# A change to a kernel

A Trainium2 kernel in raw Bass. Each change is traced through the code before it is run; then its result is given, and at the end why.

## The inputs

From the reference program:

~~~python
D_MODEL = 1024
BATCH = 1
SEQ = 512
DEPTH = 2
CHUNK = 64
Q_BLOCK = 128
PLE_DIM = 256
MIX_WIDTH = D_MODEL // 2
POOL_WINDOWS = (2, 4, 8, 16)
POOL_GROUPS = len(POOL_WINDOWS)
POOL_GROUP_DIM = MIX_WIDTH // POOL_GROUPS
CONV_WIDTH = 3
ATTN_HEADS = 4
ATTN_HEAD_DIM = MIX_WIDTH // (2 * ATTN_HEADS)
ATTN_V_DIM = 2 * ATTN_HEAD_DIM
ATTN_QK_WIDTH = ATTN_HEADS * 2 * ATTN_HEAD_DIM
ATTN_V_WIDTH = ATTN_HEADS * ATTN_V_DIM
N_BRANCHES = 3
D_IN = 4 * MIX_WIDTH + 2 * ATTN_QK_WIDTH + ATTN_V_WIDTH + N_BRANCHES * D_MODEL
D_FF = 4 * D_MODEL
EPS = 1e-6
NEG_INF = -1e30
GRID_W = 64
CTX_LEN = 256
N_EVEN = (DEPTH + 1) // 2
N_ODD = DEPTH // 2
N_MOD = 6
D_FF_2 = 4 * D_MODEL
HEAD_DIM = D_MODEL // 16
MLA_HEADS = 8
MLA_NOPE = HEAD_DIM
MLA_ROPE = HEAD_DIM // 2
MLA_V = HEAD_DIM
MLA_Q_LORA = 3 * D_MODEL // 8
MLA_KV_LORA = D_MODEL // 4
GQA_HEADS = 8
GQA_KV_HEADS = 2
GQA_DIM = HEAD_DIM
ATTN_IN = sum(ATTN_PARTS)
MIX_WIDTH_2 = MLA_HEADS * MLA_V + GQA_HEADS * GQA_DIM
def setup_inputs(seed=0):
    out = dict(first_inputs(seed))
    for name, value in second_inputs(seed + 1).items():
        if name != "x":
            out[name + "_2"] = value
    return out
def setup_inputs(seed=0):
    import zlib
    import numpy as np
    out = dict(_drawn_inputs(seed))
    spreads = {}
    factors = {'lam_q1': 4.707,
     'lam_q2': 3.337,
     'norm_ple_g': 3.513,
     'ctx_2': 7.004,
     'norm2_g_2': 8.0,
     'a_q_a_g_2': 8.0,
     'a_w_q_b_2': 5.865,
     'a_kv_a_g_2': 8.0,
     'a_q_norm_g_2': 33.458,
     'a_k_norm_g_2': 32.538,
     'h_f_freq_2': 25.332,
     'final_g_2': 2.736,
     'h_w_in_2': 3.159,
     'h_conv_w_2': 3.365,
     'h_conv_b_2': 8.0,
     'h_f_w1_2': 3.28,
     'h_f_w2_2': 3.31,
     'h_f_b2_2': 3.405,
     'h_f_w3_2': 3.234,
     'h_f_b3_2': 7.055,
     'h_f_w4_2': 3.024,
     'h_skip_2': 8.0,
     'h_w_out_2': 3.19}
    for name, (base, spread) in spreads.items():
        noise = np.random.default_rng([zlib.crc32(name.encode()), seed]).standard_normal(out[name].shape)
        drawn = base * np.exp(spread * noise) if base else spread * noise
        out[name] = jnp.asarray(drawn.astype(out[name].dtype))
    for name, factor in factors.items():
        out[name] = (out[name] * factor).astype(out[name].dtype)
    return out
~~~

## The kernel

This version passes the check below. Parts that the changes do not touch are left out, as marked.

~~~python
import math
from contextlib import ExitStack
import numpy as np
import concourse.bass as bass
from concourse import mybir
F32 = mybir.dt.float32
FR = mybir.dt.float32r
ALU = mybir.AluOpType
ACT = mybir.ActivationFunctionType
AXX = mybir.AxisListType.X
S = 512
D = 1024
NC = 256
# ... lines 14 to 19 stand in the diff
    out = []
# ... lines 21 to 42 left out
    bd = np.zeros((128, 128))
# ... lines 44 to 64 left out
    row, col = (t // 64).astype(np.float32), (t % 64).astype(np.float32)
    def angles(nf, pos):
        iv = np.float32(10000.0) ** (-np.arange(nf, dtype=np.float32) / np.float32(nf))
# ... lines 68 to 83 left out
    hi, lo = math.log(1e-2) / 0.3, math.log(1e-2) / 1.5
# ... lines 85 to 102 left out
def loads():
    out = []
    def load(tag, done, *pieces, split=True):
        p = max(x[2] for x in pieces)
        n = sum(x[-1] for x in pieces)
        out.append((tag, pieces, p, n, split, done))
    def piece(name, l, r0, kt, c0, nc, p=128):
        return (name, l, p, r0, kt, c0, nc, kt * nc)
# ... lines 111 to 118 left out
    for l in range(2):
# ... lines 120 to 140 left out
        for j in range(4):
            load(("pg", l, j), ("sum", ("pg", l, 2 * j + 1)), piece("w_ple_gate", l, 0, 8, 256 * j, 256))
            if j % 2 == 0:
                load(("pj", l, j), ("pj_lo", (l, j)), piece("w_ple_proj", l, 0, 2, 256 * j, 512), split=False)
    A, B = "a_w_in_2", "a_w_kv_b_2"
# ... lines 146 to 155 stand in the diff
    for j in range(4):
        load(("aw", j), ("sum", ("aw", 2 * j + 1)), piece("a_w_out_2", 0, 0, 8, 256 * j, 256))
# ... lines 158 to 176 left out
        self.value, self.count, self.owner, self.bank, self.place = {}, {}, {}, {}, {}
        self.counted = False
class Lane:
    def __init__(self, name, book, eng=None, sems=None):
        self.name, self.book, self.eng, self.sems = name, book, eng, sems
        self.held, self.ins, self.sig, self.steps = {}, None, None, 0
# ... lines 183 to 185 left out
    def then_inc(self, sem, key, by=1):
# ... lines 187 to 196 left out
    def wait_ge(self, sem, key):
        if self.eng is None:
            return
        n, at = self.book.value[sem, key], SHARED.get(sem, sem)
        if self.held.get(at, 0) < n:
            self.eng.wait_ge(self.sems[at], n)
            self.held[at] = n
    def settle(self):
        if self.sig is None:
            self.steps += 1
            self.then_inc(self.name + "_step", self.steps)
        self.wait_ge(*self.sig)
    def matmul(self, out, w, x, start, stop):
        return self.put(self.eng and self.eng.matmul(out, w, x, start=start, stop=stop, skip_group_check=True))
    def transpose(self, out, in_, ident):
        return self.put(self.eng and self.eng.transpose(out, in_, ident))
    def activation(self, out, in_, func, **kw):
        return self.put(self.eng and self.eng.activation(out, in_, func, **kw))
    def tensor_tensor(self, out, a, b, op):
        return self.put(self.eng and self.eng.tensor_tensor(out, a, b, op))
    def tensor_scalar(self, out, a, s1, s2, op0, op1=None):
        if op1 is None:
            return self.put(self.eng and self.eng.tensor_scalar(out, a, s1, None, op0))
        return self.put(self.eng and self.eng.tensor_scalar(out, a, s1, s2, op0, op1))
    def stt(self, out, a, s, b, op0, op1, **kw):
        return self.put(self.eng and self.eng.scalar_tensor_tensor(out=out, in0=a, scalar=s, in1=b, op0=op0, op1=op1, **kw))
# ... lines 223 to 226 left out
    def reciprocal(self, out, in_):
        return self.put(self.eng and self.eng.reciprocal(out, in_))
# ... lines 229 to 236 left out
    def take(self, lane, *freed):
        i = self.n % len(self.places)
        for e in self.free[i]:
            lane.wait_ge(*e)
        self.free[i] = freed
        self.n += 1
        return self.places[i]
def allocate(nc, ctx):
    _, NP = param_columns()
    def sb(name, shape, dt=F32):
        return ctx.enter_context(nc.sbuf_tensor(name, shape, dt))
    def twice(name, other, shape):
# ... lines 249 to 251 left out
        return plain, sb(other, [shape[0], math.prod(shape[1:])], FR)
    FA, FB = twice("FA", "FB", [128, 14336])
# ... lines 254 to 265 stand in the diff
LQ, LK, LV, LM, LG = 0, 2048, 4096, 6144, 10240
# ... lines 267 to 269 left out
MUL, ADD, SUB, MAX = ALU.mult, ALU.add, ALU.subtract, ALU.max
BLOCKS1 = [(h, q) for h in range(4) for q in range(4)]
FILL_AT = {n: i for i, n in enumerate([n for n in range(16) if n % 4][:11])}
BLOCKS2 = [(h, q) for h in range(16) for q in range(4)]
# ... lines 274 to 279 left out
def build(nc, aps, bufs, ctx, plan, offset):
# ... lines 281 to 287 stand in the diff
    halves_of = [i for i, x in enumerate(plan) if x[4]]
    ring = [i for i in halves_of if plan[i][4] is True]
    place = {i: s for s, i in enumerate(ring)}
    def before(i):
        return place[i] if i in place else place[next(x for x in ring if x > i)]
    co, o = {}, 0
    for n, w in zip(CONSTS, CWIDTH):
        co[n] = CO[:, o:o + w]
        o += w
    ident, ones = co["ident"], co["ones"]
    def col(name, l, j=0, p=128):
        c = at[(name, l)] + j
        return PR[0:p, c:c + 1]
    def ps(key, n=512, p=128, o=0):
        b = book.bank[key] if book.counted else 0
        return PS[0:p, 512 * b + o:512 * b + o + n]
    def fa(o, n, p=128):
        return FA[0:p, o:o + n]
    def fat(o, k, n=512):
        return FA[:, o + k * n:o + (k + 1) * n]
    def sc(i, a=16, b=528, p=128):
        return SC[0:p, i, a:b]
    def scr(key, a=16, b=528, p=128):
        return sc(book.place[key] if book.counted else 0, a, b, p)
    def U(k):
        return (UH[:, k, :], UL[:, k, :])
    def R(k):
        return (RH[:, k, :], RL[:, k, :])
    UHf, ULf = UH[:, :, :].rearrange("p a b -> p (a b)"), UL[:, :, :].rearrange("p a b -> p (a b)")
    RHf, RLf = RH[:, :, :].rearrange("p a b -> p (a b)"), RL[:, :, :].rearrange("p a b -> p (a b)")
# ... lines 318 to 324 stand in the diff
    def pair(tag, o, n=128):
        if tag == ("cs",):
            return FB[:, CS + o:CS + o + n], FB[:, CS + 2048 + o:CS + 2048 + o + n]
# ... lines 328 to 334 stand in the diff
    Z, T = [PB[:, 1024:1536], SSQ, sc(2), sc(3)], [PB[:, 0:512], PB[:, 512:1024]]
# ... lines 336 to 338 left out
        return U(k) if n in IN_U else R(k)
# ... lines 340 to 354 left out
        return fa(KM, 512) if n in (2, 5) else SSQ
# ... lines 356 to 361 left out
    def u_made(n, k):
        return [("u_lo_g" if k % 2 and n < 6 else "u_lo", (n, k))]
# ... lines 364 to 370 left out
    def h_made(n, k):
# ... lines 372 to 381 left out
        if n == 9:
# ... lines 383 to 392 stand in the diff
        return lambda k: MOD[:, M - 2, 40 + k, 0:1]
    def tensor_program(p):
# ... lines 395 to 406 left out
        def release(*keys):
            for key in keys:
                spare.append(book.bank[key])
        def three(out, pair_w, pair_x, start, stop):
            (a, b), (x, y) = pair_w, pair_x
            p.matmul(out, a, x, start, False)
            p.matmul(out, a, y, False, False)
            return p.matmul(out, b, x, False, stop)
        def group(key, out, items):
            n = len(items)
            for i, (w, x, made) in enumerate(items):
                for e in made:
                    p.wait_ge(*e)
                three(out, w, x, i == 0, i == n - 1)
            p.then_inc("sum", key)
# ... lines 422 to 473 left out
        def spread(n):
            p.wait_ge("diag", n)
            p.matmul(ps(("ms", n)), ones, scr(("diag", n)), True, True).then_inc("sum", ("rsb", n))
# ... lines 477 to 506 left out
                        three(ps(key), pair(("cs",), 1024 * x + 256 * t4 + 128 * f), taps(x), t4 % 2 == 0, t4 % 2 == 1)
# ... lines 508 to 526 left out
                    p.matmul(ps(key), FB[0:64, HID + 512 + 128 * t4:HID + 640 + 128 * t4], w[0:64], False, True).then_inc("sum", key)
# ... lines 528 to 683 left out
        def head_sum(l, k):
# ... lines 685 to 687 left out
            p.matmul(ps(key), co["bd"], scr(("hn", l, k)), True, True).then_inc("sum", key)
        def context_sum():
            take(("ctx",), ("ms", "ctx"))
            p.wait_ge("c_sq", 0)
            for k in range(8):
                p.matmul(ps(("ctx",), NC), ones, fa(GQ + NC * k, NC), k == 0, k == 7)
            p.then_inc("sum", ("ctx",))
        def both(tag, key, o, stride=256):
# ... lines 696 to 704 stand in the diff
            for i, x in enumerate(squares):
                p.matmul(ps(("jb",) + key, width), lhs, x, i == 0, i == len(squares) - 1)
            p.then_inc("sum", ("jb",) + key)
        def turned(key, x, rows, rot, made):
            take(("rp",) + key, ("rp_s", key))
            for e in made:
                p.wait_ge(*e)
# ... lines 712 to 767 stand in the diff
                for k in range(8):
                    if t < 2:
                        h, lo = C(k)
                        x, made = (h[:, 128 * t:128 * t + 128], lo[:, 128 * t:128 * t + 128]), [("c_lo", k)]
                    else:
                        x = (UH[:, k, 128 * t - 256:128 * t - 128], UL[:, k, 128 * t - 256:128 * t - 128])
# ... lines 774 to 790 stand in the diff
# ... lines 791 to 794 left out
                        group(key, ps(key, w), [(pair(tag, 288 + 128 * k), pairf(768 * k + o, w), [("kv_lo", (i, k))]) for k in range(2)])
# ... lines 796 to 798 left out
                    group(key, ps(key, 512, 96), [(pair(tag, 96 * k, 96), pairf(1536 + 512 * k, 512), [("cq_lo", k)]) for k in range(3)])
# ... lines 800 to 906 left out
                        group(key, ps(key), [(pair(("cs",), 1024 * x + 256 * k + 128 * f), U(k), [("sg_lo", (s, k))])
                                             for k in (2 * par, 2 * par + 1)])
# ... lines 909 to 983 left out
    def scalar_program(a):
        done = [0]
        two = Turns([0, 1])
        def w_hi(tag, ahead=1):
            while done[0] < len(halves_of) and before(halves_of[done[0]]) <= place[index[tag]] + ahead:
                i = halves_of[done[0]]
                t = plan[i][0]
                a.wait_ge("raw%d" % (i % RAWS), t)
                if t == ("cs",):
                    a.wait_ge("sum", ("bv", 63))
# ... lines 994 to 1001 stand in the diff
            if n == 0:
                a.wait_ge("ld_par", 0)
            else:
                a.wait_ge("sum", X_LAST[n] if n != 3 or k < 4 else ("pr", 0, 7))
# ... lines 1006 to 1009 left out
            a.activation(X(n, k)[0], Hs[:, k, :], ACT.Copy, scale=gain(n, k)).then_inc("e_hi", (n, k))
# ... lines 1011 to 1033 left out
        def norm_root(n):
            a.wait_ge("ms", n)
            a.activation(NST, NST, ACT.Sqrt).then_inc("rt", n)
# ... lines 1037 to 1122 left out
                                a.activation(x, ps(("up", M, q, k)), ACT.Relu).then_inc("r_relu", (M, q, k))
# ... lines 1124 to 1141 left out
        def layer(l):
# ... lines 1143 to 1147 left out
            def head_root(k):
                a.wait_ge("hn_ms", (l, k))
                a.activation(scr(("hn", l, k)), scr(("hn", l, k)), ACT.Sqrt).then_inc("hn_rt", (l, k))
# ... lines 1151 to 1202 left out
                    a.activation(PB[:, b:b + nk], ps(("sc", l, i, x), nk), ACT.Exp, bias=st[:, 1:2], scale=0.125,
                                 accum_out=st[:, 2:3]).then_inc("p_exp", (l, i, x))
# ... lines 1205 to 1279 left out
            for j in range(4):
                w_hi(("pg", l, j))
                if j % 2 == 0:
                    a.wait_ge("raw%d" % (index["pj", l, j] % RAWS), ("pj", l, j))
                    if j:
                        a.wait_ge("sum", ("pr", l, 2 * j - 1))
                    a.activation(proj(1024, 1024)[0], whole(("pj", l, j)), ACT.Copy).then_inc("pj_hi", (l, j))
                for k in (2 * j, 2 * j + 1):
                    a.wait_ge("pg_x", (l, k))
# ... lines 1289 to 1294 stand in the diff
            if l == 0:
                for k in range(4, 8):
                    early_hi(3, k)
# ... lines 1298 to 1304 stand in the diff
            a.activation(out, src, ACT.Copy).then_inc("a_in", key)
        def second_attention():
            def job_square(key, srcs, outs, made):
                for e in made:
                    a.wait_ge(*e)
                for i, (x, y) in enumerate(zip(srcs, outs)):
                    a.activation(y, x, ACT.Square)
                a.then_inc("j_sq", key)
            def job_root(key, out, src):
                a.wait_ge("j_ms", key)
# ... lines 1315 to 1388 stand in the diff
                    w_hi(("hd", h))
                    for i, (o, w) in enumerate(((0, 256), (256, 512))):
                        a.wait_ge("sum", ("hk", h, i))
                        a.wait_ge("gk2", "kr")
                        if h >= 2:
                            a.wait_ge("sum", ("bs", 4 * (h - 1) - 1))
                        a.activation(FA[0:64, KM + 768 * x + o:KM + 768 * x + o + w], ps(("hk", h, i), w, 64), ACT.Copy).then_inc("hk", (h, i))
# ... lines 1396 to 1403 left out
            def b_exp(i):
                h, q = BLOCKS2[i]
                st = ST[:, i % 4, :]
                b = 1024 * (i % 2)
                a.wait_ge("b_max", i)
                if i == 0:
# ... lines 1410 to 1417 stand in the diff
                if i + 2 < 64:
                    b_exp(i + 2)
# ... lines 1420 to 1422 left out
                a.activation(fa(PT + 768 * (i % 4), 384), ps(("bt", i, 0), 384), ACT.Copy).then_inc("b_ev", i)
# ... lines 1424 to 1541 left out
        for l in range(2):
            a.wait_ge("sum", ("lam", l))
            x = XS[:, 16 + 6 * l:22 + 6 * l]
# ... lines 1545 to 1552 stand in the diff
        norm_hi(7, ("up", 2, 0, 1), lambda k: MOD[:, 0, 24 + k, 0:1])
# ... lines 1554 to 1563 left out
    def vector_program(v):
        done = [0]
        pairs = Turns([2, 3])
        def w_lo(tag, ahead=1):
            while done[0] < len(halves_of) and before(halves_of[done[0]]) <= place[index[tag]] + ahead:
                i = halves_of[done[0]]
                t = plan[i][0]
                h, lo = pair(t, 0, plan[i][3])
                v.wait_ge("w_hi", t)
                v.tensor_tensor(lo, whole(t), h.bitcast(F32), SUB).then_inc("w_lo", t)
                done[0] += 1
# ... lines 1575 to 1628 left out
        def add_h(event, key, src, k, gate=None):
# ... lines 1630 to 1725 left out
                                v.stt(sc(s), ps(("up", M, q, k)), 0.0, rstd(n), MAX, MUL).then_inc("r_x", (M, q, k))
                            else:
                                v.tensor_tensor(sc(s), ps(("up", M, q, k)), rstd(n), MUL).then_inc("r_x", (M, q, k))
# ... lines 1729 to 1731 left out
                            y = x if q == 0 and j == 0 else ps(("up", M, q, k))
# ... lines 1733 to 1764 left out
        def layer(l):
# ... lines 1766 to 1778 left out
            def head_norm(k):
                x = fat(LQ if k < 4 else LK, k % 4)
                w = scr(("hn", l, k))
                v.wait_ge("sum", ("hn", l, k))
                v.tensor_scalar(w, ps(("hn", l, k)), 1.0 / 64, EPS, MUL, ADD).then_inc("hn_ms", (l, k))
                v.wait_ge("hn_rt", (l, k))
                v.reciprocal(w, w)
                v.settle()
                v.stt(x, x, col("q_norm_g" if k < 4 else "k_norm_g", l), w, MUL, MUL).then_inc("qk_n", (l, k))
# ... lines 1788 to 1955 left out
            for j in range(4):
# ... lines 1957 to 1965 left out
                    v.tensor_tensor(sc(s), ps(("pg", l, k)), rstd(n + 2), MUL).then_inc("pg_x", (l, k))
                for k in (2 * j, 2 * j + 1):
                    x = scr(("pg", l, k))
                    v.wait_ge("g_t", (l, "pg", k))
                    v.wait_ge("sum", ("pr", l, k))
                    v.tensor_tensor(x, ps(("pr", l, k)), x, MUL).then_inc("pr_v", (l, k))
# ... lines 1972 to 1974 left out
                    if l == 0 and 1 <= k < 5:
# ... lines 1976 to 1981 stand in the diff
        def context_norm():
# ... lines 1983 to 1985 left out
            v.tensor_scalar(r, ps(("ctx",), NC), 1.0 / D, EPS, MUL, ADD).then_inc("ms", "ctx")
# ... lines 1987 to 1994 left out
        def context_low():
            for k in range(8):
                h, lo = C(k)
                v.wait_ge("c_hi", k)
                v.stt(lo, fa(PT + NC * k, NC), MOD[:, 0, k, 1:2], h.bitcast(F32), ADD, SUB).then_inc("c_lo", k)
        def second_attention():
            turns = Turns([0, 1])
            cos_sin = {"G": (fa(TG, 512), fa(TG + 512, 512)), "M": (fa(TM, 512, 96), fa(TM + 512, 512, 96))}
            def job_mean(key, out, width, count):
                v.wait_ge("sum", ("jb",) + key)
# ... lines 2005 to 2011 stand in the diff
                v.settle()
                for i in range(2):
                    s = book.place["kvw", m, i] = pairs.take(v, ("kv_lo", (m, i)))
                    v.stt(sc(s, 16, 16 + w), fa(PT + 768 * i + o, w), col("a_kv_a_g_2", 0, i), r, MUL, MUL).then_inc("kv_w", (m, i))
                for i in range(2):
# ... lines 2017 to 2033 stand in the diff
                v.settle()
                v.stt(r, r, -0.5, y, MUL, MUL)
# ... lines 2036 to 2042 stand in the diff
# ... lines 2043 to 2047 left out
            def gq_rope(k):
# ... lines 2049 to 2100 stand in the diff
                if part == 2:
# ... lines 2102 to 2105 left out
            def maximum(i):
                st = ST[:, i % 4, :]
# ... lines 2108 to 2115 stand in the diff
                v.reciprocal(st[:, 3:4], st[:, 2:3])
                v.settle()
                v.tensor_scalar(x, x, st[:, 3:4], None, MUL).then_inc("b_p", i)
# ... lines 2119 to 2264 left out
        for l in range(2):
            q, k = at[("lam_q1", l)], at[("lam_k1", l)]
            v.tensor_tensor(XS[:, 16 + 6 * l:18 + 6 * l], PR[:, q:q + 2], PR[:, k:k + 2], MUL).then_inc("lam_z", l)
        for k in range(8):
            early_low(0, k)
            if k == 0:
# ... lines 2271 to 2278 stand in the diff
        shift_sums(7)
# ... lines 2280 to 2294 left out
    def gpsimd_program(g):
# ... lines 2296 to 2301 left out
        def norm_low(n):
            for k in (1, 3, 5, 7):
                g.wait_ge("u_hi", (n, k))
                g.tensor_tensor(UL[:, k, :], scr(("u", n, k)), UH[:, k, :].bitcast(F32), SUB).then_inc("u_lo_g", (n, k))
        def ropes():
            def turned(key, x, table, made):
                g.wait_ge("ld_c2", 0)
                g.wait_ge(*made)
                g.wait_ge("sum", ("rp",) + key)
                g.tensor_tensor(x, x, table, MUL).then_inc("rp_c", key)
# ... lines 2312 to 2318 stand in the diff
            w, w_h, w_l = (fa(FEAT + 1088 * i, 1088) for i in range(3))
# ... lines 2320 to 2503 left out
    book.counted = True
# ... lines 2505 to 2521 left out
def kernel(**inputs):
# ... lines 2523 to 2544 left out
    cs = constants()
# ... lines 2546 to 2559 left out
    both = _np.concatenate([x["c_2"][0], x["c_ctx_2"].reshape(-1)])
# ... lines 2561 to 2563 left out
    plan = loads()
# ... lines 2565 to 2569 left out
    for off, (_, pieces, p, w, _, _) in zip(offset, plan):
        dst = wall[off:off + p * w].reshape(p, w)
        c = 0
        for name, l, pp, r0, kt, c0, ncol, width in pieces:
# ... lines 2574 to 2576 left out
            blk = a[r0:r0 + pp * kt, c0:c0 + ncol].reshape(kt, pp, ncol).transpose(1, 0, 2)
# ... lines 2578 to 2584 stand in the diff
    aps["spill"] = nc.dram_tensor("spill", [128, 8 * S], _mybir.dt.float32).ap()
    aps["kspec"] = nc.dram_tensor("kspec", [8, 128, 2048], _mybir.dt.float32).ap()
    ctx = ExitStack()
    bufs = allocate(nc, ctx)
# ... lines 2589 to 2592 left out
~~~

## The check

Each version is built for the chip and then run in the instruction-level simulator with its race detector on. The run must end, and the outputs must be finite and agree with the reference within bounds. A version can fail by a data race, a semaphore race, a deadlock, NaN or inf, wrong values, a read of memory that it has not written, or a refusal by the build. The simulator fills memory that was never written with NaN and refuses most reads of bytes that still belong to an earlier tile.

## Change 1, to the kernel above

~~~diff
--- before.py
+++ after.py
@@ -14,6 +14,7 @@
 EPS = 1e-6
 RAWN = 2048
 RAWS = 2
+PLACES = 3
 NEG = -1e30
 TWO_PI = 2.0 * math.pi
 def param_layout():
@@ -146,10 +147,10 @@
     load(("kv",), ("sum", ("kv", 1, 1)), piece(A, 0, 0, 8, 384, 256))
     load(("gk",), ("sum", ("kr", 1)), *[piece(A, 0, k * 128, 1, a, n) for k in range(8)
                                         for a, n in ((1184, 128), (1184, 64), (640, 32), (1184, 32))])
+    load(("gv",), ("sum", ("cq", 2)), *[piece(A, 0, k * 128, 1, a, 128) for k in range(8) for a in (256, 1312)])
     load(("cq",), ("sum", ("cq", 1)), piece(A, 0, 0, 8, 0, 256))
     for j in range(2):
         load(("gq", j), ("sum", ("gq", 2 * j + 1)), piece(A, 0, 0, 8, 672 + 256 * j, 256))
-    load(("gv",), ("sum", ("gv", 5)), *[piece(A, 0, k * 128, 1, a, 128) for k in range(8) for a in (256, 1312)])
     load(("vm",), ("sum", ("vm", 5)), *[piece(B, 0, 128 * k, 1, 128 * h + 64, 64) for k in range(2) for h in range(8)])
     for h in range(8):
         load(("hd", h), ("sum", ("hq", h)), piece("a_w_q_b_2", 0, 0, 3, 96 * h, 96), piece(B, 0, 0, 2, 128 * h, 128))
@@ -254,12 +255,12 @@
     Hs, HB = twice("Hs", "HB", [128, 8, S])
     return dict(
         FA=FA, FB=FB, Hs=Hs, HB=HB, UH=sb("UH", [128, 8, S], FR), UL=sb("UL", [128, 8, S], FR),
-        raw=sb("raw", [128, RAWS * RAWN]), wh=sb("wh", [128, RAWS * RAWN], FR),
-        wl=sb("wl", [128, RAWS * RAWN], FR),
+        raw=sb("raw", [128, RAWS * RAWN]), wh=sb("wh", [128, PLACES * RAWN], FR),
+        wl=sb("wl", [128, PLACES * RAWN], FR),
         RH=sb("RH", [128, 8, S], FR), RL=sb("RL", [128, 8, S], FR),
         SC=sb("SC", [128, 4, 528]), PB=sb("PB", [128, 2304]), PR=sb("PR", [128, NP]),
         CO=sb("CO", [128, sum(CWIDTH)]), ST=sb("ST", [128, 8, 8]), MOD=sb("MOD", [128, 2, 48, 2]),
-        MC=sb("MC", [128, 32]), XS=sb("XS", [128, 32]), SH=sb("SH", [128, 8, 2], FR),
+        RQ=sb("RQ", [128, 36]), MC=sb("MC", [128, 32]), XS=sb("XS", [128, 32]), SH=sb("SH", [128, 8, 2], FR),
         PS=ctx.enter_context(nc.psum_tensor("PS", [128, 8 * 512], F32)))
 VM, KG, GV, GQ, KM, QM, PT, TM = 0, 3072, 4608, 5376, 7424, 8960, 9984, 13056
 TG = QM
@@ -281,7 +282,7 @@
     at, _ = param_columns()
     Hs, UH, UL, raw, wh, wl, RH, RL, FA, SC, PB, PR, CO, ST, MOD, MC, XS, SH, PS = (bufs[n] for n in (
         "Hs", "UH", "UL", "raw", "wh", "wl", "RH", "RL", "FA", "SC", "PB", "PR", "CO", "ST", "MOD", "MC", "XS", "SH", "PS"))
-    FB, HB = bufs["FB"], bufs["HB"]
+    FB, HB, RQ = bufs["FB"], bufs["HB"], bufs["RQ"]
     wall = aps["wall"]
     book = Book()
     index = {x[0]: i for i, x in enumerate(plan)}
@@ -318,7 +319,7 @@
     def pairf(o, n):
         return (RHf[:, o:o + n], RLf[:, o:o + n])
     def C(k):
-        return pairf(2048 + NC * k, NC)
+        return UHf[:, NC * k:NC * k + NC], ULf[:, NC * k:NC * k + NC]
     def whole(tag):
         i = index[tag]
         return raw[0:plan[i][2], (i % RAWS) * RAWN:(i % RAWS) * RAWN + plan[i][3]]
@@ -328,7 +329,7 @@
         if tag == ("ct",):
             return HB[:, o:o + n], HB[:, 2048 + o:2048 + o + n]
         i = index[tag]
-        a = (place[i] % RAWS) * RAWN + o
+        a = (place[i] % PLACES) * RAWN + o
         return (wh[0:plan[i][2], a:a + n], wl[0:plan[i][2], a:a + n])
     SSQ = PB[:, 1792:2304]
     FQ = PB[:, 0:512]
@@ -383,10 +384,18 @@
             return ("h_ho", k)
         return ("h_dn", (2 if n == 8 else 3, 3, k))
     X_LAST = {1: ("ao", 0, 7), 2: ("up", 0, 3, 7), 3: ("dn", 0, 3, 7), 4: ("ao", 1, 7), 5: ("up", 1, 3, 7),
-              6: ("pr", 1, 7), 7: ("gv", 5), 8: ("up", 2, 3, 7), 9: ("iv", 3, 1, 3)}
-    JOB = {("k", 0): 2048, ("k", 1): 0, ("q", 0): 1024, ("q", 1): 2048, ("q", 2): 0, ("q", 3): 1024}
+              6: ("gv", 1), 7: ("gv", 5), 8: ("up", 2, 3, 7), 9: ("iv", 3, 1, 3)}
+    JOB = {("k", 0): (1536, 1792, 256), ("k", 1): (2048, 2560, 512)}
     def job_tile(key):
-        return fa(VM + JOB[key], 512), fa(VM + JOB[key] + 512, 512)
+        r, y, w = JOB[key]
+        return fa(VM + r, w), fa(VM + y, w)
+    def latent_tile(m, i=0):
+        return fa(VM + (256 * i if m == 0 else 512 + 512 * i), (256, 512)[m])
+    def query_square(key):
+        return fa(PT + 1536 + 512 * (key[1] % 3), 512)
+    NQ = MOD[:, 1, 0:36, 1]
+    def query_root(h, q):
+        return 32 + q if h < 8 else 8 * ((h - 8) // 2) + 2 * q + h % 2
     def gate_of(M):
         if M < 2:
             return None
@@ -696,9 +705,6 @@
             p.wait_ge("w_lo", tag)
             take(key + (0,), ("a_in", key + (0,)))
             group(key + (0,), ps(key + (0,), NC), [(pair(tag, stride * k + o), C(k), [("c_lo", k)]) for k in range(8)])
-        def both_u(tag, key, o, stride=256):
-            take(key + (1,), ("a_in", key + (1,)))
-            group(key + (1,), ps(key + (1,)), [(pair(tag, stride * k + o), U(k), u_made(6, k)) for k in range(8)])
         def job_sum(key, lhs, width, squares):
             take(("jb",) + key, ("j_ms", key))
             p.wait_ge("j_sq", key)
@@ -712,56 +718,12 @@
             p.matmul(ps(("rp",) + key, 512, rows), co[rot][0:rows, 0:rows], x, True, True).then_inc("sum", ("rp",) + key)
         def second_attention():
             kv, gk = ("kv",), ("gk",)
-            for i in range(2):
-                both(kv, ("kv", i), 128 * i)
-                if i == 0:
-                    square_sums(6)
-            both(gk, ("gk",), 0)
-            spread(6)
-            both(gk, ("kr",), 128)
-            for i in range(2):
-                both_u(kv, ("kv", i), 128 * i)
             def latent_sum(m):
                 w = (256, 512)[m]
-                job_sum(("l", m), ones, w, [fa(VM + 1024 * m + 512 * i, w) for i in range(2)])
-            latent_sum(0)
-            both_u(gk, ("gk",), 0)
-            both_u(gk, ("kr",), 128)
-            p.wait_ge("w_lo", ("cq",))
-            for m in range(2):
-                key = ("cq", m)
-                take(key, ("a_in", key))
-                group(key, ps(key), [(pair(("cq",), 256 * k + 128 * m), U(k), u_made(6, k)) for k in range(8)])
-                if m == 0:
-                    latent_sum(1)
-            def gq(k):
-                if k % 2 == 0:
-                    p.wait_ge("w_lo", ("gq", k // 2))
-                take(("gq", k), ("a_in", ("gq", k)))
-                group(("gq", k), ps(("gq", k)), [(pair(("gq", k // 2), 256 * i + 128 * (k % 2)), U(i), u_made(6, i)) for i in range(8)])
+                job_sum(("l", m), ones, w, [latent_tile(m, i) for i in range(2)])
             def head_job(key):
-                width = 256 if key == ("k", 0) else 512
-                job_sum(key, co["bd"], width, [job_tile(key)[0][:, 0:width]])
-            def gq_turn(k):
-                turned(("q", k), fat(GQ, k), 128, "rotG", [("j_x", ("q", k)), ("ld_c2", 0)])
-            gq(0)
-            head_job(("k", 0))
-            head_job(("k", 1))
-            turned(("kr",), fa(KM + 256, 512, 96), 96, "rotM", [("a_in", ("kr", 1)), ("ld_c2", 0)])
-            gq(1)
-            head_job(("q", 0))
-            turned(("gk",), fa(KG + 256, 512), 128, "rotG", [("j_x", ("k", 1)), ("ld_c2", 0)])
-            gq(2)
-            head_job(("q", 1))
-            gq(3)
-            gq_turn(0)
-            head_job(("q", 2))
-            p.wait_ge("w_lo", ("gv",))
-            take(("cq", 2), ("a_in", ("cq", 2)))
-            group(("cq", 2), ps(("cq", 2)), [(pair(("gv",), 256 * k), U(k), u_made(6, k)) for k in range(8)])
-            head_job(("q", 3))
-            gq_turn(1)
-            for t in range(6):
+                job_sum(key, co["bd"], JOB[key][2], [job_tile(key)[1]])
+            def gv(t):
                 key = ("gv", t)
                 take(key, ("a_in", key))
                 items = []
@@ -774,17 +736,87 @@
                         made = u_made(6, k)
                     items.append((x, pair(("gv",), 256 * k + 128), made))
                 group(key, ps(key, 128), items)
-                if t == 0:
-                    gq_turn(2)
-                if t == 2:
-                    gq_turn(3)
-            job_sum(("c",), ones, 512, [fa(VM + 512 * i, 512) for i in range(3)])
-            p.wait_ge("w_lo", ("vm",))
-            for t in range(6):
+            def cq(m):
+                key, tag, o = ("cq", m), *((("gv",), 0) if m == 2 else (("cq",), 128 * m))
+                p.wait_ge("w_lo", tag)
+                take(key, ("cq_lo", m), ("j_sq", ("c", m)))
+                group(key, ps(key), [(pair(tag, 256 * k + o), U(k), u_made(6, k)) for k in range(8)])
+            def gq(k):
+                if k % 2 == 0:
+                    p.wait_ge("w_lo", ("gq", k // 2))
+                take(("gq", k), ("j_sq", ("q", k)))
+                group(("gq", k), ps(("gq", k)), [(pair(("gq", k // 2), 256 * i + 128 * (k % 2)), U(i), u_made(6, i)) for i in range(8)])
+            def gq_turn(k):
+                turned(("q", k), fat(GQ, k), 128, "rotG", [("a_in", ("gq", k)), ("ld_c2", 0)])
+            def latent_query_sums():
+                for m in range(3):
+                    p.wait_ge("j_sq", ("c", m))
+                for i in range(4):
+                    for m in range(3):
+                        p.matmul(ps(("rq",), 1, o=32 + i), query_square(("c", m))[:, 128 * i:128 * i + 128], ones[:, 0:1], m == 0, m == 2)
+                p.then_inc("sum", ("cs",))
+            def query_sums(k):
+                p.wait_ge("j_sq", ("q", k))
+                for i in range(4):
+                    p.matmul(ps(("rq",), 2, o=8 * k + 2 * i), query_square(("q", k))[:, 128 * i:128 * i + 128], co["bd"][:, 0:128:64], True, True)
+                p.then_inc("sum", ("rq", k))
+            def vm(t):
                 key = ("vm", t)
                 take(key, ("a_in", key))
                 group(key, ps(key), [(pairf(768 * k + 128 * t, 128), pair(("vm",), 512 * k, 512),
                                       [("kv_lo", (0, k)), ("kv_lo", (1, k))]) for k in range(2)])
+            both(kv, ("kv", 0), 0)
+            square_sums(6)
+            both(kv, ("kv", 1), 128)
+            both(gk, ("gk",), 0)
+            spread(6)
+            both(gk, ("kr",), 128)
+            p.wait_ge("w_lo", ("gv",))
+            for t in range(2):
+                gv(t)
+            latent_sum(0)
+            head_job(("k", 0))
+            jobs = [(kv, ("kv", 0, 1), 0), (kv, ("kv", 1, 1), 128), (gk, ("gk", 1), 0), (gk, ("kr", 1), 128)]
+            for tag, key, o in jobs:
+                take(key, ("a_in", key))
+            for k in range(8):
+                for e in u_made(6, k):
+                    p.wait_ge(*e)
+                for tag, key, o in jobs:
+                    three(ps(key), pair(tag, 256 * k + o), U(k), k == 0, k == 7)
+                    if k == 7:
+                        p.then_inc("sum", key)
+            gv(2)
+            gv(3)
+            latent_sum(1)
+            gv(4)
+            gv(5)
+            head_job(("k", 1))
+            turned(("kr",), fa(KM + 256, 512, 96), 96, "rotM", [("a_in", ("kr", 1)), ("ld_c2", 0)])
+            cq(2)
+            cq(0)
+            turned(("gk",), fa(KG + 256, 512), 128, "rotG", [("j_x", ("k", 1)), ("ld_c2", 0)])
+            cq(1)
+            take(("rq",), ("rq_ms", 0), held=True)
+            gq(0)
+            latent_query_sums()
+            gq(1)
+            gq_turn(0)
+            query_sums(0)
+            gq(2)
+            gq_turn(1)
+            query_sums(1)
+            gq(3)
+            gq_turn(2)
+            query_sums(2)
+            p.wait_ge("w_lo", ("vm",))
+            for t in range(3):
+                vm(t)
+            gq_turn(3)
+            query_sums(3)
+            release(("rq",))
+            for t in range(3, 6):
+                vm(t)
             def head(h, part):
                 x, tag = h % 2, ("hd", h)
                 if part == 0:
@@ -994,8 +1026,8 @@
                 elif t == ("ct",):
                     a.wait_ge("spill", 0)
                     a.wait_ge("u_w", (8, 7))
-                elif place[i] >= RAWS:
-                    a.wait_ge(*plan[ring[place[i] - RAWS]][5])
+                elif place[i] >= PLACES:
+                    a.wait_ge(*plan[ring[place[i] - PLACES]][5])
                 a.activation(pair(t, 0, plan[i][3])[0], whole(t), ACT.Copy).then_inc("w_hi", t)
                 done[0] += 1
         def early_hi(n, k):
@@ -1289,6 +1321,8 @@
                     a.activation(scr(("pg", l, k)), scr(("pg", l, k)), ACT.Sigmoid).then_inc("g_t", (l, "pg", k))
                 for k in (2 * j, 2 * j + 1):
                     stream(n + 3, k)
+                if l == 1 and j == 2:
+                    context_hi()
                 if l == 1 and j == 1:
                     a.wait_ge("ms", "ctx")
                     a.activation(fa(PT + 2048, 256), fa(PT + 2048, 256), ACT.Sqrt).then_inc("rt", "ctx")
@@ -1298,7 +1332,7 @@
         def context_hi():
             for k in range(8):
                 a.wait_ge("c_w", k)
-                a.wait_ge("sum", ("pg", 1, 7))
+                a.wait_ge("sum", ("dn", 1, 3, 7))
                 a.activation(C(k)[0], fa(PT + NC * k, NC), ACT.Identity, bias=MOD[:, 0, k, 1:2]).then_inc("c_hi", k)
         def evict(key, out, src):
             a.wait_ge("sum", key)
@@ -1315,74 +1349,74 @@
                 a.activation(out, src, ACT.Sqrt).then_inc("j_rt", key)
             def latent_square(m):
                 o, w = ((0, 256), (256, 512))[m]
-                job_square(("l", m), [fa(PT + 768 * i + o, w) for i in range(2)], [fa(VM + 1024 * m + 512 * i, w) for i in range(2)],
+                job_square(("l", m), [fa(PT + 768 * i + o, w) for i in range(2)], [latent_tile(m, i) for i in range(2)],
                            [("a_in", ("kv", 0, m)), ("a_in", ("kv", 1, m))])
+            def latent_root(m):
+                job_root(("l", m), latent_tile(m), latent_tile(m))
             def latent_hi(m):
                 o, w = ((0, 256), (256, 512))[m]
-                job_root(("l", m), fa(VM + 1024 * m, w), fa(VM + 1024 * m, w))
                 for i in range(2):
                     a.wait_ge("kv_w", (m, i))
                     a.activation(pairf(768 * i + o, w)[0], scr(("kvw", m, i), 16, 16 + w), ACT.Copy).then_inc("kv_hi", (m, i))
-            for i in range(2):
-                evict(("kv", i, 0), fa(PT + 768 * i, 256), ps(("kv", i, 0), 256))
-                if i == 0:
-                    norm_root(6)
+            def head_square(m):
+                job_square(("k", m), [(fa(KG, 256), fa(KG + 256, 512))[m]], [job_tile(("k", m))[1]], [("a_in", ("gk", m))])
+            def head_root(m):
+                r, y = job_tile(("k", m))
+                job_root(("k", m), y, r)
+            def gv(t):
+                evict(("gv", t), fa(GV + 128 * t, 128), ps(("gv", t), 128))
+            def cq(m):
+                a.wait_ge("sum", ("cq", m))
+                a.activation(pairf(1536 + 512 * m, 512)[0], ps(("cq", m)), ACT.Copy, scale=col("a_q_a_g_2", 0, m)).then_inc("cq_hi", m)
+                a.activation(query_square(("c", m)), ps(("cq", m)), ACT.Square).then_inc("j_sq", ("c", m))
+            def gq(k):
+                a.wait_ge("sum", ("gq", k))
+                a.activation(fat(GQ, k), ps(("gq", k)), ACT.Copy, scale=col("a_q_norm_g_2", 0)).then_inc("a_in", ("gq", k))
+                a.wait_ge("sum", ("rq", 0) if k == 3 else ("cs",))
+                a.activation(query_square(("q", k)), ps(("gq", k)), ACT.Square).then_inc("j_sq", ("q", k))
+            evict(("kv", 0, 0), fa(PT, 256), ps(("kv", 0, 0), 256))
+            norm_root(6)
+            evict(("kv", 1, 0), fa(PT + 768, 256), ps(("kv", 1, 0), 256))
             evict(("gk", 0), fa(KG, 256), ps(("gk", 0), 256))
+            a.wait_ge("pg_x", (1, 7))
             evict(("kr", 0), fa(KM, 256, 96), ps(("kr", 0), 256, 96))
             latent_square(0)
+            head_square(0)
+            gv(0)
+            gv(1)
             norm_hi(6, None, lambda k: MOD[:, 0, k, 0:1])
+            head_root(0)
+            latent_root(0)
+            latent_hi(0)
+            w_hi(("gv",))
             for i in range(2):
                 evict(("kv", i, 1), fa(PT + 768 * i + 256, 512), ps(("kv", i, 1)))
             latent_square(1)
-            latent_hi(0)
-            w_hi(("gk",))
             evict(("gk", 1), fa(KG + 256, 512), ps(("gk", 1)))
+            head_square(1)
             evict(("kr", 1), fa(KM + 256, 512, 96), ps(("kr", 1), 512, 96))
+            gv(2)
+            gv(3)
             w_hi(("cq",))
-            for m in range(2):
-                evict(("cq", m), fa(PT + 1536 + 512 * m, 512), ps(("cq", m)))
+            latent_root(1)
+            gv(4)
+            gv(5)
             latent_hi(1)
-            def head_square(key):
-                if key[0] == "k":
-                    x, made = (fa(KG, 256), fa(KG + 256, 512))[key[1]], ("a_in", ("gk", key[1]))
-                else:
-                    x, made = fat(GQ, key[1]), ("a_in", ("gq", key[1]))
-                w = 256 if key == ("k", 0) else 512
-                before = {("k", 0): None, ("k", 1): ("kv_lo", (0, 1)), ("q", 0): ("kv_lo", (1, 1)), ("q", 1): ("j_x", ("k", 0)),
-                          ("q", 2): ("j_x", ("k", 1)), ("q", 3): ("j_x", ("q", 0))}[key]
-                job_square(key, [x], [job_tile(key)[0][:, 0:w]], [made] + ([before] if before else []))
-            def head_root(key):
-                w = 256 if key == ("k", 0) else 512
-                v, y = job_tile(key)
-                job_root(key, y[:, 0:w], v[:, 0:w])
-            for m in range(2):
-                head_square(("k", m))
-            for k in range(4):
-                if k % 2 == 0:
-                    w_hi(("gq", k // 2))
-                evict(("gq", k), fat(GQ, k), ps(("gq", k)))
-                if k == 0:
-                    head_root(("k", 0))
-                    head_root(("k", 1))
-                else:
-                    head_root(("q", k - 1))
-                head_square(("q", k))
-            w_hi(("gv",))
-            evict(("cq", 2), fa(PT + 1536 + 1024, 512), ps(("cq", 2)))
-            head_root(("q", 3))
-            job_square(("c",), [fa(PT + 1536 + 512 * i, 512) for i in range(3)], [fa(VM + 512 * i, 512) for i in range(3)],
-                       [("a_in", ("cq", 2)), ("j_x", ("q", 2)), ("j_x", ("q", 3))])
+            head_root(1)
+            cq(2)
+            w_hi(("gq", 0))
+            cq(0)
+            cq(1)
+            gq(0)
+            w_hi(("gq", 1))
+            for k in range(1, 4):
+                gq(k)
+            w_hi(("vm",))
             for t in range(6):
-                evict(("gv", t), fa(GV + 128 * t, 128), ps(("gv", t), 128))
-            w_hi(("vm",))
-            job_root(("c",), fa(VM, 512), fa(VM, 512))
-            for k in range(3):
-                a.wait_ge("cq_w", k)
-                a.wait_ge("sum", ("gv", 5))
-                a.activation(pairf(1536 + 512 * k, 512)[0], scr(("cqw", k)), ACT.Copy).then_inc("cq_hi", k)
-            for t in range(6):
-                a.wait_ge("cq_lo", 2)
+                a.wait_ge("j_x", ("k", 1))
                 evict(("vm", t), fat(VM, t), ps(("vm", t)))
+            a.wait_ge("rq_ms", 0)
+            a.activation(RQ[:, :], RQ[:, :], ACT.Sqrt).then_inc("rq_rt", 0)
             def head(h, part):
                 x = h % 2
                 if part == 0:
@@ -1410,8 +1444,9 @@
                     a.wait_ge("u_w", (6, 7))
                 if i >= 3:
                     a.wait_ge("sum", ("bt", i - 3, 1))
+                c = query_root(h, q)
                 a.activation(PB[:, 768 * (i % 3):768 * (i % 3) + 768], PS[:, b:b + 768], ACT.Exp, bias=st[:, 1:2],
-                             scale=(1.0 / math.sqrt(96.0) if h < 8 else 0.125), accum_out=st[:, 2:3]).then_inc("b_exp", i)
+                             scale=RQ[:, c:c + 1], accum_out=st[:, 2:3]).then_inc("b_exp", i)
             for i in range(2):
                 b_exp(i)
             for i in range(64):
@@ -1545,8 +1580,7 @@
             a.activation(x[:, 2:4], ps(("lam", l), 2), ACT.Exp).then_inc("lam_e", l)
         for l in range(2):
             layer(l)
-        w_hi(("kv",))
-        context_hi()
+        w_hi(("kv",), 2)
         second_attention()
         w_hi(("up", 2, 0, 0))
         norm_root(7)
@@ -1976,6 +2010,8 @@
                         early_low(3, k - 1)
                 if l == 1 and j == 1:
                     context_norm()
+                if l == 1 and j == 2:
+                    context_low()
             if l == 0:
                 for k in range(4, 8):
                     early_low(3, k)
@@ -2005,7 +2041,7 @@
                 v.tensor_scalar(out, ps(("jb",) + key, width), 1.0 / count, EPS, MUL, ADD).then_inc("j_ms", key)
             def latent(m):
                 o, w = ((0, 256), (256, 512))[m]
-                r = fa(VM + 1024 * m, w)
+                r = latent_tile(m)
                 job_mean(("l", m), r, w, 256)
                 v.wait_ge("j_rt", ("l", m))
                 v.reciprocal(r, r)
@@ -2017,17 +2053,12 @@
                     h, lo = pairf(768 * i + o, w)
                     v.wait_ge("kv_hi", (m, i))
                     v.tensor_tensor(lo, scr(("kvw", m, i), 16, 16 + w), h.bitcast(F32), SUB).then_inc("kv_lo", (m, i))
-            def job_tiles(key):
-                w = 256 if key == ("k", 0) else 512
-                r, y = (t[:, 0:w] for t in job_tile(key))
-                x = (fa(KG, 256), fa(KG + 256, 512))[key[1]] if key[0] == "k" else fat(GQ, key[1])
-                return w, r, y, x
-            def head_mean(key):
-                w, r, y, x = job_tiles(key)
-                job_mean(key, r, w, 64)
-            def head_norm(key):
-                w, r, y, x = job_tiles(key)
-                v.wait_ge("j_rt", key)
+            def head_mean(m):
+                job_mean(("k", m), job_tile(("k", m))[0], JOB["k", m][2], 64)
+            def head_norm(m):
+                r, y = job_tile(("k", m))
+                x = (fa(KG, 256), fa(KG + 256, 512))[m]
+                v.wait_ge("j_rt", ("k", m))
                 v.reciprocal(y, y)
                 v.settle()
                 v.tensor_tensor(r, r, y, MUL)
@@ -2036,7 +2067,24 @@
                 v.settle()
                 v.stt(r, r, 1.5, y, ADD, MUL)
                 v.settle()
-                v.stt(x, x, col("a_%s_norm_g_2" % key[0], 0), r, MUL, MUL).then_inc("j_x", key)
+                v.stt(x, x, col("a_k_norm_g_2", 0), r, MUL, MUL).then_inc("j_x", ("k", m))
+            def cq_low(m):
+                h, lo = pairf(1536 + 512 * m, 512)
+                v.wait_ge("cq_hi", m)
+                v.stt(lo, ps(("cq", m)), col("a_q_a_g_2", 0, m), h.bitcast(F32), MUL, SUB).then_inc("cq_lo", m)
+            def query_roots():
+                v.wait_ge("sum", ("cs",))
+                v.wait_ge("sum", ("rq", 3))
+                v.tensor_scalar(RQ[:, 0:32], ps(("rq",), 32), 1.0 / 64, EPS, MUL, ADD)
+                v.tensor_scalar(RQ[:, 32:36], ps(("rq",), 4, o=32), 1.0 / 384, EPS, MUL, ADD).then_inc("rq_ms", 0)
+                v.wait_ge("rq_rt", 0)
+                v.reciprocal(RQ[:, :], RQ[:, :])
+                v.settle()
+                v.tensor_scalar(RQ[:, 0:32], RQ[:, 0:32], 0.125, None, MUL)
+                v.tensor_scalar(RQ[:, 32:36], RQ[:, 32:36], 1.0 / math.sqrt(96.0), None, MUL)
+                v.settle()
+                v.tensor_scalar(NQ, RQ[:, :], -1.0, None, MUL)
+                v.settle()
             def rope(key, x, p, table):
                 s = turns.take(v, ("rp", key))
                 v.wait_ge("ld_c2", 0)
@@ -2049,52 +2097,31 @@
                 rope(("q", k), fat(GQ, k), 128, "G")
             norm(6)
             gains(7)
+            head_mean(0)
             latent(0)
-            w_lo(("gk",))
+            w_lo(("gv",))
+            head_norm(0)
             w_lo(("cq",))
             latent(1)
-            w_lo(("gq", 0))
-            head_mean(("k", 0))
-            head_mean(("k", 1))
-            head_norm(("k", 0))
-            head_norm(("k", 1))
+            head_mean(1)
+            head_norm(1)
             rope(("kr",), fa(KM + 256, 512, 96), 96, "M")
             v.settle()
             v.tensor_copy(FA[64:96, KM + 768:KM + 1536], FA[64:96, KM:KM + 768]).then_inc("gk2", "kr")
-            head_mean(("q", 0))
-            head_norm(("q", 0))
-            w_lo(("gq", 1))
+            w_lo(("gq", 0))
+            cq_low(2)
+            cq_low(0)
             rope(("gk",), fa(KG + 256, 512), 128, "G")
             v.settle()
             v.tensor_copy(FA[0:64, KG + 768:KG + 1536], FA[64:128, KG:KG + 768]).then_inc("gk2", 0)
             v.tensor_copy(FA[64:128, KG + 768:KG + 1536], FA[0:64, KG:KG + 768]).then_inc("gk2", 1)
-            head_mean(("q", 1))
-            head_norm(("q", 1))
-            gq_rope(0)
-            head_mean(("q", 2))
-            head_norm(("q", 2))
-            w_lo(("gv",))
-            head_mean(("q", 3))
-            head_norm(("q", 3))
-            gq_rope(1)
-            gq_rope(2)
+            cq_low(1)
+            w_lo(("gq", 1))
+            for k in range(3):
+                gq_rope(k)
+            w_lo(("vm",))
             gq_rope(3)
-            w_lo(("vm",))
-            r = fa(VM, 512)
-            job_mean(("c",), r, 512, 384)
-            v.wait_ge("j_rt", ("c",))
-            v.reciprocal(r, r)
-            v.settle()
-            def latent_low(k):
-                h, lo = pairf(1536 + 512 * k, 512)
-                v.wait_ge("cq_hi", k)
-                v.tensor_tensor(lo, scr(("cqw", k)), h.bitcast(F32), SUB).then_inc("cq_lo", k)
-            for k in range(3):
-                s = book.place["cqw", k] = pairs.take(v, ("cq_lo", k))
-                v.stt(sc(s), fa(PT + 1536 + 512 * k, 512), col("a_q_a_g_2", 0, k), r, MUL, MUL).then_inc("cq_w", k)
-                if k:
-                    latent_low(k - 1)
-            latent_low(2)
+            query_roots()
             def head(h, part):
                 if part == 0:
                     w_lo(("hd", h))
@@ -2108,8 +2135,8 @@
                 v.wait_ge("sum", ("bs", i))
                 v.reduce_max(st[:, 0:1], PS[:, 1024 * (i % 2):1024 * (i % 2) + 768])
                 v.settle()
-                v.tensor_scalar(st[:, 1:2], st[:, 0:1], -1.0 / math.sqrt(96.0) if BLOCKS2[i][0] < 8 else -0.125, None,
-                                MUL).then_inc("b_max", i)
+                c = query_root(*BLOCKS2[i])
+                v.tensor_scalar(st[:, 1:2], st[:, 0:1], NQ[:, c:c + 1], None, MUL).then_inc("b_max", i)
             def weights(i):
                 st, x = ST[:, i % 4, :], PB[:, 768 * (i % 3):768 * (i % 3) + 768]
                 v.wait_ge("b_exp", i)
@@ -2271,8 +2298,7 @@
                 w_lo(("qk", 0, 0), 0)
         for l in range(2):
             layer(l)
-        w_lo(("kv",))
-        context_low()
+        w_lo(("kv",), 2)
         gains(6)
         second_attention()
         w_lo(("up", 2, 0, 0))
@@ -2312,7 +2338,7 @@
             turned(("kr",), fa(KM + 256, 512, 96), fa(TM, 512, 96), ("a_in", ("kr", 1)))
             turned(("gk",), fa(KG + 256, 512), fa(TG, 512), ("j_x", ("k", 1)))
             for k in range(4):
-                turned(("q", k), fat(GQ, k), fa(TG, 512), ("j_x", ("q", k)))
+                turned(("q", k), fat(GQ, k), fa(TG, 512), ("a_in", ("gq", k)))
             for h in range(8):
                 turned(("h", h), fa(QM + 512 * (h % 2), 512, 96), fa(TM, 512, 96), ("hq", h))
         def features():
@@ -2578,7 +2604,7 @@
             dst[:pp, c:c + width] = blk.reshape(pp, width)
             c += width
     arrays["wall"] = wall
-    nc = _bacc.Bacc("TRN2", target_bir_lowering=False, num_devices=1)
+    nc = _bacc.Bacc("TRN2", target_bir_lowering=False, num_devices=1, dynamic_dma_scratch_size=1024)
     aps = {n: nc.dram_tensor("in_" + n, list(a.shape), _mybir.dt.float32, kind="ExternalInput").ap()
            for n, a in arrays.items()}
     aps["out"] = nc.dram_tensor("outT", [D, S], _mybir.dt.float32, kind="ExternalOutput").ap()
~~~

### Trace

1. Hunks in order.
- `PLACES = 3`; the `gv` load moves before `cq`, and its done event becomes `("cq", 2)`.
- `wh`, `wl` grow to 3 x 2048 columns; `RQ` [128, 36] is new.
- `C(k)` moves from R to the flat first four rows of U; `pair` indexes by `% PLACES`.
- `X_LAST[6]`, `JOB`, `job_tile`, `latent_tile`, `query_square`, `NQ`, `query_root` change.
- The tensor program of the second attention is reordered, with a held bank `rq`.
- Scalar: `w_hi` reuse distance 3, `context_hi` inside layer 1, `cq`/`gq` evictions scaled by the gain, root `RQ`, `scale=RQ[...]`.
- Vector: `context_low` moves, `cq_low` and `query_roots` replace the query norms, bias from `NQ`.
- GpSimd waits `a_in` for `q`. DMA scratch is 1024.

2. Space. Per partition: FA 57344 (FB taken as its alias), Hs 16384, UH/UL/RH/RL 65536, raw 16384, wh+wl 49152, SC 8448, PB 9216. ST, MOD, MC, XS, SH, RQ add 256+768+128+128+64+144 = 1488. The sum is 223952. The Trainium skill gives 224 KiB active, 229376 bytes, less the descriptor scratch, now 1024, so about 4,200 bytes stay for PR and CO. The old version left about 5,400. The widths of PR and CO are left out, so the total cannot be closed. Net growth is 16384+144-15360 = 1168 bytes. This stays an open risk.

3. Weight slots. Call `kv` place P: `gk` P+1, `gv` P+2, `cq` P+3, `gq0` P+4, `gq1` P+5, `vm` P+6. `kv`, `gk`, `gv` fill all three slots. `cq` waits `sum (kv,1,1)`, the last `kv` reader, since the `jobs` loop reads `kv` only through its first two keys. `gq0` waits `(kr,1)`, the last of `gk`. `gq1` waits `(cq,2)`: `gv(0..5)` precede `cq(2)` on TensorE, which is also the last `gv` reader. `vm` waits `(cq,1)`, and the order is cq 2, 0, 1. Each done event is the last reader.

4. Does `gv` deadlock? TensorE waits `p.wait_ge("w_lo", ("gv",))` before `gv(0)`, ScalarE needs `sum (gv,1)` before `norm_hi(6...)`, and VectorE is in `norm(6)` before its own `w_lo(("gv",))`. That would be a cycle, but `w_hi(("kv",), 2)` and `w_lo(("kv",), 2)` run through place P+2 before `second_attention()`. The cycle is absent.

5. Further order, first trip. VectorE does `head_mean(0)`, then `latent(0)`; ScalarE does `head_root(0)`, `latent_root(0)`, `latent_hi(0)`. Each needs only what was already issued. `w_lo(("gv",))` looks ahead to `cq`; ScalarE's `w_hi(("gv",))` waits for its load and for the jobs loop. `w_lo(("cq",))` needs `w_hi(gq0)`, made after `gv(3)`, which needs no later vector work. `latent(1)` pairs with `latent_root(1)` and `latent_hi(1)`; `head_mean(1)` with `head_root(1)`, ahead of ScalarE's `cq(2)`. TensorE's `turned(("gk",)...)` waits `j_x (k,1)`, made before VectorE needs any `cq`.

6. Late order. ScalarE `gq(0)` waits `("cs",)`, issued after TensorE's `gq(0)`. `gq(3)` waits `(rq,0)`, issued before TensorE's `gq(3)`. VectorE's `w_lo(("vm",))` follows ropes 0 to 2, whose turns precede TensorE's wait for `vm`; rope 3's turn follows `vm(2)`, and VectorE asks for it after `w_lo`. `query_roots` comes last, and the six `vm` evictions before `rq_ms` depend on none of it. No cycle appears. The bodies of `take` and `Turns` use are partly left out; with eight banks, or seven while `rq` is held, each reused bank is freed by an event from an earlier stage (`vm(0)` follows `j_sq (q,0)`, `vm(2)` follows `rp_s` of `q0`).

7. `C(k)` in U. Rows 0 to 3 hold the MLP's hidden values, last read by `("dn", 1, 3, 7)`, and `context_hi` waits for that. Could the projection pair live there? Layer 0 lets norm 3 write rows below 4 after `dn`, and only rows 4 up wait for `("pr", 0, 7)`, so the pair is in the upper rows. Norm 6 overwrites the context afterwards: its readers `both(...)`, `gv(0)`, `gv(1)` all precede `sum (gv,1)`, which ScalarE's own `gv(1)` eviction awaits just before `norm_hi(6)`.

8. `X_LAST[7]` still names `("gv", 5)`. Is norm 7 free to overwrite early? Norm 7 writes R, whose last reader is `("hq", 7)`, and ScalarE awaits `sum (hq,7)` before it writes the high part. Covered by that wait.

9. FA tiles. Latent squares use VM 0..512 and 512..1536, key tiles 1536..2048 and 2048..3072, all disjoint. `vm(t)` overwrites them after `j_x (k,1)` and after `kv_lo`, which TensorE awaited. `query_square` slots PT+1536+512*(key%3): q0..q2 wait `cs`, q3 reuses slot 0 after `(rq,0)`. The `kv` evictions at PT wait for sums that needed every `c_lo`. `kr` at KM gains the wait `pg_x (1,7)`, protecting norm 5's `rstd`.

10. The `rq` bank. `latent_query_sums` writes columns 32..35 as three-step groups one after another; `query_sums(k)` writes columns 8k+2i, two at a time, single step. `start` clears bits across the bank, but the Trainium skill states that data stay, and no group is open then. Stationary is [128,128], moving [128,1] or [128,2], all plain fp32. VectorE reads after `cs` and `(rq,3)`; the bank is released against `rq_ms`.

11. Shared reads: after `cq_hi`, VectorE's `stt(lo, ps(("cq", m))...)` can run beside ScalarE's `Square` of the same bank. The Trainium skill says two reading engines collide on silicon too. Nothing printed orders them, so this is a real hazard on the chip. Both only read, so no memory value depends on the order; a detector looking for a write among the pair would not mark it.

12. Values. Output partitions of `rq` are tokens of block i, so `RQ` scales query rows. `query_root`: h = 8, q = 0 gives 0; h = 15, q = 3 gives 24+6+1 = 31; h = 0, q = 3 gives 35. Rope and both projections are linear, so the per-token root can leave the queries. `NQ` is -RQ, so bias and scale agree, and the scale is positive. The Newton step is lost for queries; an ulp-sized scale error acts on large scores but looks small against bounds. `settle()` separates the writes of `RQ` and `NQ`, and `b_max` carries both to ScalarE. `NQ` uses the context column of the second modulation; the printed lines read only column 0 of that layer.

13. Weighing. No certain fault turned up. The riskiest new access is the `cq` bank read by two engines, then the byte total with unseen PR and CO, then query precision. The riskiest ordering, `gv` before norm 6, is closed by `w_lo(("kv",), 2)`. The forecast is a pass.

Verdict before the run: it passes the check (chance of passing: 75 in 100).

### Result

The version failed with a data race.

~~~text
PsumBankConflict: PSUM bank conflict (core 0): DVE READ(PS) and the earlier Activation READ(PS) both use PSUM bank 7, partitions 0-31, and nothing orders them: the earlier instruction is Activation instruction #766 and engine DVE is only synchronized with Activation instructions through #765.
Prior Instruction I-18668 : ACT Activation out=[dt.float32@FA_set+11520:[[14336, 128], [1, 512]]] in=[dt.float32@PS_set+3584:[[4096, 128], [1, 512]], 0, 1, 0] func=ActivationFunctionType.Square  update:S[s_squares]++1
Current Instruction I-23148 : DVE TensorScalarPtr wait:S[s_highs]>=14 out=[dt.float32r@RL_set+1536:[[4096, 128], [1, 512]]] in=[dt.float32@PS_set+3584:[[4096, 128], [1, 512]], dt.float32@PR_set+222:[[355, 128], [1, 1]], dt.float32@RH_set+1536:[[4096, 128], [1, 512]]] op0=AluOpType.mult reverse0=False op1=AluOpType.subtract reverse1=False apply_transpose=False is_tensor_scalar_addr=False is_scalar_tensor_tensor=True is_tensor_tensor_scan=False negate_second_output=False  update:S[s_lows]++1
~~~

## Trying a fix

Step 11 found this fault. Its `Square` is Activation #766, reading PS+3584 in bank 7; `cq_low(0)`, writing RL+1536, is synchronized only through #765. A repair must make `cq_low` also wait for `j_sq` of `("c", m)`, which covers all three calls.

~~~diff
--- before.py
+++ after.py
@@ -2072,4 +2072,5 @@
                 h, lo = pairf(1536 + 512 * m, 512)
                 v.wait_ge("cq_hi", m)
+                v.wait_ge("j_sq", ("c", m))
                 v.stt(lo, ps(("cq", m)), col("a_q_a_g_2", 0, m), h.bitcast(F32), MUL, SUB).then_inc("cq_lo", m)
             def query_roots():
~~~

ScalarE issues `Square` directly after the high copy, with no wait between them, and its event is already counted for TensorE. The added wait orders both reads of the bank and cannot close a cycle. No tile or event is added. The later `gq` banks are read by ScalarE alone. What remains is a fault hidden behind this one: the unseen users of `MOD` column 1, or query precision without the Newton step. A pass is more likely than not. Chance of passing: 77 in 100.

The patched version passed the check.

The run confirms that the wait closes the conflict and that nothing behind it fails the check; the patched version was not run on a chip. It cures the fault and gives up the overlap of VectorE's read with the `Square`. The sentence "A repair must make `cq_low` also wait for `j_sq`" is too strong: another way is to put the `Square` before the `Copy`, so that `cq_hi` comes after both reads.

## Why change 1 failed

The deciding rule is in the Trainium skill's PSUM page: two engines on one bank and quadrant at once collide, reads against reads included.

Before the change, `evict` copied each of these banks to FA; the squares and the `stt` read FA, and `a_in` freed the bank, so ScalarE was its only reader.

On a chip, reads that overlap would raise an error status and mostly return wrong data.

The trace in hindsight. Step 11 found the exact pair and then closed it with "a detector looking for a write among the pair would not mark it". That assumed, unchecked, that the checker ignores pairs of reads. The check section lists a data race without saying that one of the accesses must be a write, and step 11 itself had called the pair a real hazard on the chip.

Its "Nothing printed orders them" holds for m = 0 and m = 1 but not for m = 2. VectorE's `w_lo(("gq", 0))`, just before `cq_low(2)`, looks ahead to `("gq", 1)` and waits for that tile's `w_hi`, which ScalarE makes after `cq(2)` with its `Square`.

Step 13 then ranked this bank as a risk while stating "No certain fault turned up". The missing order could be read from the printed lines alone and does not depend on timing.

Step 2's byte sum recounts correctly at 223952, with about 4,200 left, and the build accepted the space. Steps 4, 6 and 7 agree with the printed code and with the patched version's pass, which also leaves `NQ` as it was.

To carry over. When a change makes a second engine read a PSUM bank directly, check that each of its accesses is ordered, before or after, against every access of the first engine to the same bank and quadrant, not just against the instruction whose result it needs; two reads collide too.
